# A change to a kernel

A Trainium2 kernel in raw Bass. Each change is traced through the code before it is run; then its result is given, and at the end why.

## The inputs

From the reference program:

~~~python
D_MODEL = 1024
BATCH = 1
SEQ = 256
DEPTH = 1
HEAD_DIM = 64
A_HEADS = 8
B_HEADS = 8
N_SELF_HEADS = A_HEADS + B_HEADS
W_A = A_HEADS * HEAD_DIM
W_B = B_HEADS * HEAD_DIM
MOBA_BLOCK = 256
MOBA_TOPK = 3
MOBA_Q_CHUNK = 64
Q_BLOCK = 128
DSA_KV_RANK = 256
IDX_HEADS = 8
IDX_DIM = 32
DSA_TOPK = 256
REL_BUCKETS = 32
REL_MAX_DIST = 128
X_HEADS = 4
W_X = X_HEADS * HEAD_DIM
MEM_LEN = 256
N_GROUPS = 4
EXPERTS_PER_GROUP = 8
N_EXPERTS = N_GROUPS * EXPERTS_PER_GROUP
EXPERT_TOPK = 2
D_EXPERT = 512
MOE_BLOCK = 256
EPS = 1e-6
NEG = -1e30
OFF_AQ = 0
OFF_AK = OFF_AQ + W_A
OFF_AV = OFF_AK + W_A
OFF_BQ = OFF_AV + W_A
OFF_CKV = OFF_BQ + W_B
OFF_IQ = OFF_CKV + DSA_KV_RANK
OFF_IK = OFF_IQ + IDX_HEADS * IDX_DIM
OFF_IW = OFF_IK + IDX_DIM
OFF_GA = OFF_IW + IDX_HEADS
OFF_GB = OFF_GA + D_MODEL
IN_COLS = OFF_GB + D_MODEL
kernel_name = 'hybrid_moba_dsa_hmoe_block'
_drawn_inputs = setup_inputs
def setup_inputs(seed: int = 0) -> dict:
    key = jax.random.key(seed)
    ks = jax.random.split(key, 26)
    def nrm(k, shape, scale):
        return jax.random.normal(k, shape, jnp.float32) * scale
    def gain(k, shape):
        return 1.0 + 0.02 * jax.random.normal(k, shape, jnp.float32)
    L = DEPTH
    return {
        'x': nrm(ks[0], (BATCH, SEQ, D_MODEL), 1.0),
        'mem': nrm(ks[1], (BATCH, MEM_LEN, D_MODEL), 1.0),
        'rel_bias': nrm(ks[2], (REL_BUCKETS, N_SELF_HEADS), 0.5),
        'final_norm': gain(ks[3], (D_MODEL,)),
        'norm_mix': gain(ks[4], (L, D_MODEL)),
        'w_in': nrm(ks[5], (L, D_MODEL, IN_COLS), D_MODEL ** -0.5),
        'ckv_norm': gain(ks[6], (L, DSA_KV_RANK)),
        'w_uk': nrm(ks[7], (L, DSA_KV_RANK, W_B), DSA_KV_RANK ** -0.5),
        'w_uv': nrm(ks[8], (L, DSA_KV_RANK, W_B), DSA_KV_RANK ** -0.5),
        'w_oa': nrm(ks[9], (L, W_A, D_MODEL), W_A ** -0.5),
        'w_ob': nrm(ks[10], (L, W_B, D_MODEL), W_B ** -0.5),
        'w_out': nrm(ks[11], (L, D_MODEL, D_MODEL), D_MODEL ** -0.5),
        'norm_x': gain(ks[12], (L, D_MODEL)),
        'mem_norm': gain(ks[13], (L, D_MODEL)),
        'wq_x': nrm(ks[14], (L, D_MODEL, W_X), D_MODEL ** -0.5),
        'wk_x': nrm(ks[15], (L, D_MODEL, W_X), D_MODEL ** -0.5),
        'wv_x': nrm(ks[16], (L, D_MODEL, W_X), D_MODEL ** -0.5),
        'wo_x': nrm(ks[17], (L, W_X, D_MODEL), W_X ** -0.5),
        'norm_moe': gain(ks[18], (L, D_MODEL)),
        'w_group': nrm(ks[19], (L, D_MODEL, N_GROUPS), D_MODEL ** -0.5),
        'b_group': nrm(ks[20], (L, N_GROUPS), 0.01),
        'w_router': nrm(ks[21], (L, D_MODEL, N_EXPERTS), D_MODEL ** -0.5),
        'b_router': nrm(ks[22], (L, N_EXPERTS), 0.01),
        'w1': nrm(ks[23], (L, N_EXPERTS, D_MODEL, D_EXPERT), D_MODEL ** -0.5),
        'w3': nrm(ks[24], (L, N_EXPERTS, D_MODEL, D_EXPERT), D_MODEL ** -0.5),
        'w2': nrm(ks[25], (L, N_EXPERTS, D_EXPERT, D_MODEL), D_EXPERT ** -0.5),
    }
def setup_inputs(seed=0):
    import zlib
    import numpy as np
    out = dict(_drawn_inputs(seed))
    spreads = {}
    factors = {'final_norm': 9.034,
     'ckv_norm': 4.828,
     'norm_x': 4.887,
     'mem_norm': 4.769,
     'b_group': 33.496,
     'b_router': 43.473,
     'norm_moe': 8.0}
    for name, (base, spread) in spreads.items():
        noise = np.random.default_rng([zlib.crc32(name.encode()), seed]).standard_normal(out[name].shape)
        drawn = base * np.exp(spread * noise) if base else spread * noise
        out[name] = jnp.asarray(drawn.astype(out[name].dtype))
    for name, factor in factors.items():
        out[name] = (out[name] * factor).astype(out[name].dtype)
    return out
~~~

## The kernel

This version passes the check below. Parts that the changes do not touch are left out, as marked.

~~~python
import math
from contextlib import ExitStack
import numpy as np
import concourse.bass as bass
from concourse import mybir
ALU = mybir.AluOpType
# ... lines 7 to 13 stand in the diff
TT = T // P
KD = D // P
# ... lines 16 to 18 left out
IDX_HEADS, IDX_DIM = 8, 32
# ... lines 20 to 25 left out
D_E = 512
# ... lines 27 to 35 left out
C_IK = C_IQ + IDX_HEADS * IDX_DIM
C_GA = C_IK + IDX_DIM + IDX_HEADS
C_GB = C_GA + D
SLOTS = 32
# ... lines 40 to 47 stand in the diff
UNROLL = 2
# ... lines 49 to 79 left out
CHUNKS = ["ckv_iq", "aq", "ak", "av", "kx_vx", "ga0", "ga1", "uk_uv", "bq", "gb0", "gb1",
          "oa", "ob", "out0", "out1", "qx_ox"]
LAST_JOB = {"ckv_iq": "ckv", "aq": "aq1", "ak": "ak1", "av": "av1", "kx_vx": "vm", "ga0": "ga1", "ga1": "ga3",
            "uk_uv": "vb1", "bq": "bq1", "gb0": "gb1", "gb1": "gb3", "oa": "oa3", "ob": "ob3", "out0": "out1",
# ... lines 84 to 99 stand in the diff
def is_w2(q):
    return q % MOE_CHUNKS >= 8
def moe_slot(q):
    return MOE_SLOTS[q % MOE_RING]
# ... lines 104 to 112 left out
def decoder_layer(nc, x, mem, rel_bias, final_norm, norm_mix, w_in, ckv_norm, w_uk, w_uv, w_oa, w_ob,
                  w_out, norm_x, mem_norm, wq_x, wk_x, wv_x, wo_x, norm_moe, w_group, b_group,
                  w_router, b_router, w1, w3, w2, consts, buckets, below, out):
    with ExitStack() as ctx:
        def sb(name, shape, dt=F32):
            return ctx.enter_context(nc.sbuf_tensor(name, shape, dt))
# ... lines 119 to 141 stand in the diff
        aqT, akT, kbT = (attn_data[:, 1, i * 1024:(i + 1) * 1024].rearrange("p (a b) -> p a b", a=4) for i in range(3))
        av = attn_data[:, 1, 3072:4096].rearrange("p (a b) -> p a b", a=TT)
# ... lines 144 to 151 left out
        vm = memory_kv_data[:, 512:1024].rearrange("p (a b) -> p a b", a=2)
# ... lines 153 to 156 left out
        w_ikw = sb("w_ikw", [P, KD, IDX_DIM + IDX_HEADS])
        w_rt = sb("w_rt", [P, KD, GROUPS + EXPERTS])
        b_rt = sb("b_rt", [P, GROUPS + EXPERTS])
        gain = sb("gain", [P, 5, KD])
# ... lines 161 to 186 left out
        ckvT = iqT
# ... lines 188 to 208 left out
        ps = ctx.enter_context(nc.psum_tensor("ps", [P, 8, 512], F32))
        turned = ps[:, 2:6, :].rearrange("p b (k t) -> p (b k) t", k=2)
# ... lines 211 to 223 left out
        rstd_set = [sem(f"rstd_set{t}") for t in range(TT)]
# ... lines 225 to 234 stand in the diff
        idx_done, relu_set, idx_added = sem("idx_done"), sem("relu_set"), sem("idx_added")
# ... lines 236 to 240 left out
        o_done, o_copied = sem("o_done"), sem("o_copied")
        gates_set = sem("gates_set")
        merged_set = sem("merged_set")
        resid_set = sem("resid_set")
# ... lines 245 to 270 left out
        def job_computed(eng, name):
            b, n = job(name)
            eng.wait_ge(proj_done[b], n)
            return ps[:, b, :]
        def job_evacuated(eng, name):
            b, n = job(name)
            eng.wait_ge(proj_free[b], n)
# ... lines 278 to 285 left out
        def weights(name):
            if name in ("iq", "ckv"):
                return "ckv_iq", halves("ckv_iq")[:, ("iq", "ckv").index(name)]
            if name in ("km", "vm"):
                return "kx_vx", halves("kx_vx")[:, ("km", "vm").index(name)]
            if name == "qx":
                return "qx_ox", halves("qx_ox")[:, 0]
            stem, i = name[:-1], int(name[-1])
            if stem in ("oa", "ob"):
# ... lines 295 to 310 stand in the diff
        def weights_landed(eng, name):
            if name == "ikw":
                eng.wait_ge(ikw_in, 16)
            elif name == "iq":
# ... lines 315 to 344 stand in the diff
                    dst = chunk(name)[:, at:at + n].rearrange("p (k n) -> p k n", n=src.shape[2])
                    sp.dma_start(dst, src).then_inc(slot_in[c % RING], 16)
# ... lines 347 to 351 left out
            sp.dma_start(gain[:, 0, :], norm_mix[0].rearrange("(p k) -> p k", k=KD)).then_inc(gain0_in, 16)
            sp.dma_start(halves("ckv_iq")[:, 0], cols(C_IQ, 256)).then_inc(iq_in, 16)
            sp.dma_start(w_ikw[:], cols(C_IK, IDX_DIM + IDX_HEADS)).then_inc(ikw_in, 16)
# ... lines 355 to 361 left out
            with nc.allow_non_contiguous_dma(reason="gains of 1024 numbers, once"):
                sp.dma_start(gain[:, 1, :], mem_norm[0].rearrange("(k p) -> p k", p=P)).then_inc(gain_in, 16)
            fill("aq", [cols(C_AQ, 512)])
            fill("ak", [cols(C_AK, 512)])
            with nc.allow_non_contiguous_dma(reason="gains of 1024 numbers, once"):
                sp.dma_start(gain[:, 2, :], norm_x[0].rearrange("(k p) -> p k", p=P)).then_inc(small_in, 16)
                sp.dma_start(gain[:, 4, :], norm_moe[0].rearrange("(k p) -> p k", p=P)).then_inc(small_in, 16)
                sp.dma_start(w_rt[:, :, 0:GROUPS], w_group[0].rearrange("(k p) n -> p k n", k=KD)).then_inc(small_in, 16)
            sp.dma_start(w_rt[:, :, GROUPS:], w_router[0].rearrange("(k p) n -> p k n", k=KD)).then_inc(small_in, 16)
# ... lines 371 to 397 left out
            def load(q, e0):
                e = e0 + (q // MOE_CHUNKS) * SHARE
                j = q % MOE_CHUNKS
                if j < 8:
                    src = (w1v, w3v)[j % 2][:, bass.ds(e, SHARE), (j // 2) * 2 * D_E:(j // 2 + 1) * 2 * D_E]
                else:
                    src = w2v[:, bass.ds(e, SHARE), (j - 8) * D:(j - 7) * D]
                s = moe_slot(q)
                dst = ring[s].rearrange("p (e n) -> p e n", e=SHARE)
                if j < 8:
                    sp.dma_start(dst, src).then_inc(slot_in[s], 16)
                else:
                    sp.dma_start(dst[:, :, 0:512], src[:, :, 0:512]).then_inc(slot_in[s], 16)
                    sp.dma_start(dst[:, :, 512:D], src[:, :, 512:D]).then_inc(right_in[s], 16)
# ... lines 412 to 425 left out
                load_part(r * TURNS + (TURNS - 1), (TURNS - 1) * per_turn, MOE_RING, TURN_CHUNKS)
# ... lines 427 to 434 stand in the diff
                else:
# ... lines 436 to 439 left out
            sp.dma_start(fgain, final_norm.rearrange("(a d) -> a d", a=1).to_broadcast([P, D])).then_inc(fgain_in, 16)
# ... lines 441 to 453 left out
        def _(pe):
            def turn(src, ready):
                for t in range(TT):
                    pe.wait_ge(ready[t], 1)
                    for b in range(4):
                        for k in range(2 * b, 2 * b + 2):
                            m = pe.transpose(turned[:, k, t * P:(t + 1) * P], src[:, t, k * P:(k + 1) * P], ident)
                        if t == TT - 1:
                            m.then_inc(turn_done, 1)
            def turn_residual(b):
                pe.wait_ge(resid_set, b + 1)
                for k in range(2 * b, 2 * b + 2):
# ... lines 466 to 476 stand in the diff
                if n > 1:
                    pe.wait_ge(proj_free[b], n - 1)
# ... lines 479 to 556 stand in the diff
                    q = 32 * h
# ... lines 558 to 560 left out
                m.then_inc(idx_done, 1)
# ... lines 562 to 568 stand in the diff
            turn(mem_sb, mem_scaled)
            job_evacuated(pe, "ckv")
            o = begin("ckvT")
            for r in range(2):
                for t in range(TT):
                    m = pe.transpose(o[:, r * T + t * P:r * T + (t + 1) * P],
# ... lines 575 to 584 stand in the diff
                        job_evacuated(pe, name)
                if n == 4:
                    for name in ("bq0", "bq1", "kb0", "kb1"):
# ... lines 588 to 596 left out
                m.then_inc(s_done, 1)
# ... lines 598 to 604 stand in the diff
# ... lines 605 to 607 left out
            def weigh(n):
# ... lines 609 to 617 left out
                c0 = (n % 4) * P
# ... lines 619 to 626 left out
            def latent():
# ... lines 628 to 665 stand in the diff
# ... lines 666 to 743 left out
            def expert_step(turn, u):
# ... lines 745 to 758 left out
                for q in range(8):
# ... lines 760 to 771 left out
                    value, _, per_turn, _ = moe_landed(u * MOE_CHUNKS + q)
# ... lines 773 to 823 left out
        def _(act):
            def square(src, n, t, junk, signal):
                return act.activation(junk, src, ACT.Square, accum_out=ssq[:, n, t:t + 1]).then_inc(signal, 1)
# ... lines 827 to 849 stand in the diff
            act.wait_ge(x_in[0], 16)
            square(x_sb[:, 0, :], 0, 0, xn[:, 0, :], squares[0])
# ... lines 852 to 866 stand in the diff
            act.activation(mem_sb[:, 0, :], mem_sb[:, 0, :], ACT.Copy, scale=rstd[:, 1, 0:1]).then_inc(mem_scaled[0], 1)
            act.wait_ge(gain_in, 16 * 2)
# ... lines 869 to 875 stand in the diff
            act.wait_ge(crstd_set, 1)
            for t in range(TT):
                m = act.activation(ckvn[:, t, :].rearrange("p (k q) -> p k q", k=2),
# ... lines 879 to 886 stand in the diff
            evacuates(m, "ckvT")
            def pair(buf, i):
                return buf[:, 2 * i:2 * i + 2, :].rearrange("p a b -> p (a b)")
            def by_rows(o):
                return o.rearrange("p (t n) -> p t n", t=TT)
# ... lines 892 to 901 stand in the diff
                    for t in range(TT):
                        seg = slice(0, P) if t == 0 else slice(P, 3 * P)
# ... lines 904 to 907 left out
            def copy_probT(n):
# ... lines 909 to 911 left out
# ... lines 912 to 918 stand in the diff
                o = job_computed(act, f"{branch}{i}")
                buf = ga if branch == "ga" else gb
                m = act.activation(pair(buf, i), o, ACT.Tanh, scale=0.5)
                evacuates(m, f"{branch}{i}")
            for n in range(9):
# ... lines 924 to 929 left out
                for i, name in enumerate(names):
                    if name[0] == "g":
                        gate_job(name[:2], int(name[2]))
                    elif name[0] == "b":
# ... lines 934 to 958 stand in the diff
                act.wait_ge(xmax_set, h + 1)
                for t in range(TT):
                    m = act.activation(xprob[:, h, t, :], ps[:, 2 + h, t * MEM:(t + 1) * MEM], ACT.Exp,
                                       scale=qscale[:, t:t + 1], bias=xnmax[:, h, t:t + 1],
                                       accum_out=xsum[:, h, t:t + 1])
                m.then_inc(xexp_set, 1)
            def cross_copy(h):
                act.wait_ge(xpT_done, h + 1)
                act.activation(xprobT[:, h].rearrange("p a b -> p (a b)"), ps[:, 6, :], ACT.Copy).then_inc(xpT_copied_a, 1)
# ... lines 968 to 975 left out
            for i in range(4):
                act.wait_ge(xturned, i + 1)
                act.activation(xT[:, 4 * (i % 2):4 * (i % 2) + 4, (i // 2) * P:(i // 2 + 1) * P],
                               ps[:, 2 + i, :].rearrange("p (k t) -> p k t", k=4), ACT.Copy).then_inc(xT_copied, 1)
# ... lines 980 to 982 left out
            act.activation(rlT[:, 0:P], ps[0:N_RT, 6, 0:P], ACT.Copy).then_inc(logitsT_copied, 1)
# ... lines 984 to 1020 left out
            act.activation(xn[:, 1, :], xn[:, 1, :], ACT.Copy, scale=rstd[:, 5, 1:2]).then_inc(out_set[1], 1)
        @block.vector
        def _(dve):
# ... lines 1024 to 1032 left out
            def square(src, n, junk):
                dve.tensor_tensor_reduce(junk, src, src, 1.0, 0.0, ALU.mult, ALU.add,
                                         ssq[:, n, 1:2]).then_inc(squares[1], 1)
# ... lines 1036 to 1051 stand in the diff
            square(x_sb[:, 1, :], 0, xn[:, 1, :])
# ... lines 1053 to 1073 stand in the diff
            dve.wait_ge(const_in, 16)
            job_evacuated(dve, "ikw")
            for b in range(2):
                dve.wait_ge(relu_set, b + 1)
                for h in range(4):
                    if b + h:
                        wait_marked()
                    for t in range(TT):
                        seg = slice(0, P) if t == 0 else slice(P, 3 * P)
                        first = const[:, K_CAUSAL:K_CAUSAL + 3 * P][:, seg]
                        m = dve.scalar_tensor_tensor(score[:, seg], relu4[:, h, seg], iw[:, t, 4 * b + h:4 * b + h + 1],
                                                     first if b + h == 0 else score[:, seg], ALU.mult, ALU.add)
                    if h < 3 or b == 1:
                        mark(m)
# ... lines 1088 to 1097 stand in the diff
                    m = dve.max(top8[:, t, :], score[:, segs[t]])
                mark(m)
                wait_marked()
                for t in range(TT):
# ... lines 1102 to 1112 stand in the diff
                dve.wait_ge(s_done, n + 1)
# ... lines 1114 to 1116 left out
                buf = logit[:, n % 2]
                dve.scalar_tensor_tensor(buf[:, :, P:3 * P], ps[:, b0:b0 + 2, P:3 * P], SCALE,
                                         bias[:, 2 * n:2 * n + 2, :], ALU.mult, ALU.add)
                dve.scalar_tensor_tensor(buf[:, :, 0:P], ps[:, b0:b0 + 2, 0:P], SCALE,
                                         bias[:, 2 * n:2 * n + 2, P:T], ALU.mult, ALU.add).then_inc(s_read, 1)
# ... lines 1122 to 1125 left out
                dve.tensor_reduce(nmax[:, n, 1:4:2], buf[:, :, P:3 * P], AX_X, ALU.max, negate=True).then_inc(max_set, 1)
            def normalise(n):
                dve.wait_ge(exp_set, n + 1)
                then(dve.reciprocal(erec[:, n, :], esum[:, n, :]))
                for h in range(2):
                    for t in range(TT):
                        m = dve.tensor_scalar(logit[:, n % 2, h, segs[t]], logit[:, n % 2, h, segs[t]],
                                              erec[:, n, 2 * h + t:2 * h + t + 1], None, ALU.mult)
                m.then_inc(prob_set, 1)
            def copy_probT(n):
                dve.wait_ge(probT_done, 2 * n + 2)
# ... lines 1137 to 1148 stand in the diff
                names = SLOT_JOBS[n]
                if n == 6:
                    dve.wait_ge(gates_set, 1)
                for i, name in enumerate(names):
                    if name[:2] == "oa":
# ... lines 1154 to 1169 stand in the diff
            for i in range(4):
                o = job_computed(dve, f"ob{i}")
# ... lines 1172 to 1182 stand in the diff
                job_evacuated(dve, name)
                dve.sem_inc(signal, 1)
            dve.wait_ge(small_in, 16 * 7)
            dve.tensor_tensor(w_rt[:], w_rt[:], gain[:, 4, :].unsqueeze(2).to_broadcast([P, KD, N_RT]),
                              ALU.mult).then_inc(router_set, 1)
# ... lines 1188 to 1197 stand in the diff
            dve.tensor_scalar(qscale[:], rstd[:, 2, :], SCALE, None, ALU.mult).then_inc(qscale_set, 1)
            dve.wait_ge(qscale_set, 1)
            def cross_max(h):
# ... lines 1201 to 1203 left out
                dve.tensor_tensor(xnmax[:, h, :], xnmax[:, h, :], qscale[:], ALU.mult).then_inc(xmax_set, 1)
# ... lines 1205 to 1314 left out
            for t in (1, 0):
                if t == 0:
                    dve.wait_ge(fsq, 1)
                dve.tensor_tensor(xn[:, t, :].rearrange("p (c n) -> p c n", c=2), ps[:, 2 * t:2 * t + 2, :],
                                  fgain.rearrange("p (c n) -> p c n", c=2), ALU.mult).then_inc(gained, 1)
            dve.wait_ge(gained, 2)
            dve.wait_ge(frstd_set, 1)
            dve.tensor_scalar(xn[:, 0, :], xn[:, 0, :], rstd[:, 5, 0:1], None, ALU.mult).then_inc(out_set[0], 1)
        @block.gpsimd
        def _(pool):
            steps = [0]
            def inverse_rms(n, t, width, signal):
                steps[0] += 1
                pool.tensor_scalar(var[:, n, t], ssq[:, n, t], 1.0 / width, EPS, ALU.mult, ALU.add).then_inc(pool_step, 1)
# ... lines 1329 to 1338 left out
            inverse_rms(4, slice(0, 2), RANK, crstd_set)
            def finish_gates(buf, branch):
                for i in range(4):
# ... lines 1342 to 1351 stand in the diff
                pool.wait_ge(fsq, t + 1)
                inverse_rms(5, slice(t, t + 1), D, frstd_set)
# ... lines 1354 to 1356 left out
# ... lines 1357 to 1363 stand in the diff
            for n, a in arrays.items()]
# ... lines 1365 to 1368 left out
~~~

## The check

Each version is built for the chip and then run in the instruction-level simulator with its race detector on. The run must end, and the outputs must be finite and agree with the reference within bounds. A version can fail by a data race, a semaphore race, a deadlock, NaN or inf, wrong values, a read of memory that it has not written, or a refusal by the build. The simulator fills memory that was never written with NaN and refuses most reads of bytes that still belong to an earlier tile.

## Change 1, to the kernel above

~~~diff
--- before.py
+++ after.py
@@ -7,7 +7,6 @@
 ACT = mybir.ActivationFunctionType
 AX_X = mybir.AxisListType.X
 F32 = mybir.dt.float32
-F32R = mybir.dt.float32r
 I32 = mybir.dt.int32
 P = 128
 T, D = 256, 1024
@@ -40,8 +39,8 @@
 SHARE = P // SLOTS
 STEPS = EXPERTS // SHARE
 ROUNDS = T // SLOTS
-RING = 3
-MOE_SLOTS = [6, 7, 1, 2, 3, 4, 5, 8, 0]
+RING = 6
+MOE_SLOTS = [4, 5, 6, 7, 0, 1, 2, 8, 3]
 MOE_RING = len(MOE_SLOTS)
 SLOT = 4096
 MOE_CHUNKS = 12
@@ -84,16 +83,8 @@
             "out1": "out3", "qx_ox": "xo3"}
 PARTS = {"uk_uv": 2, "kx_vx": 2, "qx_ox": 2}
 assert (len(CHUNKS) - 1) % RING == MOE_SLOTS[-1]
-SPLITS = (["iq", "ikw", "ckv", "aq0", "aq1", "ak0", "ak1", "av0", "av1", "km", "vm"] + [f"ga{i}" for i in range(4)]
-          + ["bq0", "bq1", "gb0", "gb1", "gb2", "oa0", "gb3", "oa1", "oa2", "oa3"]
-          + [f"ob{i}" for i in range(4)] + [f"out{i}" for i in range(4)] + ["qx"])
 SLOT_JOBS = [[], ["km", "vm"], ["ga0", "ga1"], ["ga2", "ga3"], ["bq0", "bq1"], ["gb0", "gb1"], ["gb2", "oa0"],
              ["gb3", "oa1"], ["oa2", "oa3"]]
-POOL_LOW = ("oa0", "oa1", "oa3", "ob1", "ob3", "out1")
-IKW = 4 * IDX_DIM + IDX_HEADS
-def low_parts(name):
-    by_pool = name in POOL_LOW
-    return by_pool, sum((n in POOL_LOW) == by_pool for n in SPLITS[:SPLITS.index(name) + 1])
 def landed(name):
     c = CHUNKS.index(name)
     return c % RING, 16 * sum(PARTS.get(CHUNKS[i], 1) for i in range(c % RING, c + 1, RING))
@@ -119,23 +110,13 @@
         def sem(name):
             return ctx.enter_context(nc.semaphore(name))
         slots_own = sb("slots_own", [P, RING, SLOT])
-        with ExitStack() as early:
-            def sb_early(name, shape):
-                return early.enter_context(nc.sbuf_tensor(name, shape, F32R))
-            o_parts = sb_early("o_parts", [P, 4, 4, T])
-            w_high = sb_early("w_high", [P, 2, 2048])
-            w_low = sb_early("w_low", [P, 2, 2048])
-        oA, oB = (o_parts[:, 0], o_parts[:, 1]), (o_parts[:, 2], o_parts[:, 3])
-        tT_high, tT_low = (o_parts[:, i:i + 2].rearrange("p a b t -> p (a b) t") for i in (0, 2))
-        slots_late = sb("slots_late", [P, 3, SLOT])
         attn_data = sb("attn_data", [P, 2, SLOT])
         x_sb = sb("x_sb", [P, TT, D])
         xn = sb("xn", [P, TT, D])
-        with ExitStack() as early:
-            h_high, h_low = (early.enter_context(nc.sbuf_tensor(f"h_{p}", [P, KD, T], F32R)) for p in ("high", "low"))
         slot_last = sb("slot_last", [P, SLOT])
-        ring = ([slots_own[:, i, :] for i in range(RING)] + [slots_late[:, i, :] for i in range(3)]
-                + [attn_data[:, i, :] for i in range(2)] + [slot_last[:]])
+        hT, tT = (slot_last[:, i * KD * T:(i + 1) * KD * T].rearrange("p (k t) -> p k t", k=KD) for i in range(2))
+        ring = ([slots_own[:, i, :] for i in range(RING)] + [attn_data[:, i, :] for i in range(2)] + [slot_last[:]])
+        oA, oB = sb("oA", [P, 4, T]), sb("oB", [P, 4, T])
         ga = sb("ga", [P, KD, T])
         gb = sb("gb", [P, KD, T])
         bias = attn_data[:, 0, :].rearrange("p (h c) -> p h c", h=2 * HEADS)
@@ -225,10 +206,7 @@
         xn_set = [sem(f"xn_set{t}") for t in range(TT)]
         mem_scaled = [sem(f"mem_scaled{t}") for t in range(TT)]
         turn_done = sem("turn_done")
-        h_high_set, h_low_set = sem("h_high_set"), sem("h_low_set")
-        split_high = sem("split_high")
-        low_set = (sem("low_set_v"), sem("low_set_p"))
-        o_split, merge_added, merge_high = sem("o_split"), sem("merge_added"), sem("merge_high")
+        scaled_a, scaled_v = sem("scaled_a"), sem("scaled_v")
         biasrow_done, biasrow_set = sem("biasrow_done"), sem("biasrow_set")
         proj_done = [sem(f"proj_done{i}") for i in range(2)]
         proj_free = [sem(f"proj_free{i}") for i in range(2)]
@@ -295,16 +273,6 @@
                 return stem, chunk(stem).rearrange("p (k n) -> p k n", k=4)[:, :, 256 * i:256 * i + 256]
             c = f"{stem}{i // 2}" if stem in ("ga", "gb", "out") else stem
             return c, w512(c)[:, :, 256 * (i % 2):256 * (i % 2) + 256]
-        def part(buf, name):
-            k, n = (KD, IKW) if name == "ikw" else weights(name)[1].shape[1:]
-            return buf[:, SPLITS.index(name) % 2, 0:k * n].rearrange("p (k n) -> p k n", k=k)
-        def pieces(name, buf):
-            dst = part(buf, name)
-            if name != "ikw":
-                return [(weights(name)[1], dst)]
-            keys = w_ikw[:, :, 0:IDX_DIM].unsqueeze(2).to_broadcast([P, KD, 4, IDX_DIM])
-            return [(keys, dst[:, :, 0:4 * IDX_DIM].rearrange("p k (j d) -> p k j d", j=4)),
-                    (w_ikw[:, :, IDX_DIM:], dst[:, :, 4 * IDX_DIM:])]
         def chunk_landed(eng, name):
             s, v = landed(name)
             eng.wait_ge(slot_in[s], v)
@@ -315,30 +283,16 @@
                 eng.wait_ge(iq_in, 16)
             else:
                 chunk_landed(eng, weights(name)[0])
-        def weights_split(eng, name):
-            by_pool, n = low_parts(name)
-            eng.wait_ge(low_set[by_pool], n)
-        def low_weights(eng, name):
-            eng.wait_ge(split_high, SPLITS.index(name) + 1)
-            for (src, low), (_, high) in zip(pieces(name, w_low), pieces(name, w_high)):
-                m = eng.tensor_tensor(low, src, high.bitcast(F32), ALU.subtract)
-            m.then_inc(low_set[low_parts(name)[0]], 1)
         w_in2, w_out2 = w_in[0], w_out[0]
         block = ctx.enter_context(nc.Block())
         @block.sync
         def _(sp):
             def cols(c0, n):
                 return w_in2.rearrange("(p k) n -> p k n", k=KD)[:, :, c0:c0 + n]
-            def chunk_done(name):
-                if name in SPLITS:
-                    weights_split(sp, SPLITS[SPLITS.index(name) - 1])
-                    weights_split(sp, name)
-                else:
-                    job_computed(sp, name)
             def fill(name, parts):
                 c = CHUNKS.index(name)
                 if c >= RING:
-                    chunk_done(LAST_JOB[CHUNKS[c - RING]])
+                    job_computed(sp, LAST_JOB[CHUNKS[c - RING]])
                 at = 0
                 for src in parts:
                     n = src.shape[1] * src.shape[2]
@@ -427,8 +381,8 @@
             for q in range(MOE_RING):
                 s = MOE_SLOTS[q]
                 if s < RING:
-                    chunk_done(LAST_JOB[[c for i, c in enumerate(CHUNKS) if i % RING == s][-1]])
-                elif s == 8 or s < 6:
+                    job_computed(sp, LAST_JOB[[c for i, c in enumerate(CHUNKS) if i % RING == s][-1]])
+                elif s == 8:
                     job_computed(sp, "qx")
                 elif s == 6:
                     sp.wait_ge(s_read, 8)
@@ -466,11 +420,10 @@
                     for t in range(TT):
                         m = pe.transpose(turned[:, k, t * P:(t + 1) * P], x_sb[:, t, k * P:(k + 1) * P], ident)
                 m.then_inc(turn_done, 1)
-            h = (h_high, h_low)
-            def h_ready(n):
+            def scaled_ready(n):
                 def ready(k):
                     if k % 2 == 0:
-                        pe.wait_ge(h_low_set, 4 * n + k // 2 + 1)
+                        pe.wait_ge((scaled_a, scaled_v)[k // 2 % 2], 2 * n + k // 4 + 1)
                 return ready
             def begin(name):
                 b, n = job(name)
@@ -479,78 +432,59 @@
                 return ps[:, b, :]
             def end(ins, name):
                 ins.then_inc(proj_done[job(name)[0]], 1)
-            def columns(name, w, src, blocks, width):
+            def columns(name, w, src, ready=None):
                 o = begin(name)
                 kk = w.shape[1]
-                for i, c in enumerate(blocks):
+                for i in range(2):
                     for k in range(kk):
-                        m = pe.matmul(o[:, i * width:(i + 1) * width], w[:, k, c * P:(c + 1) * P], src[:, k, :],
+                        if ready and i == 0:
+                            ready(k)
+                        m = pe.matmul(o[:, i * T:(i + 1) * T], w[:, k, i * P:(i + 1) * P], src[:, k, :],
                                       start=(k == 0), stop=(k == kk - 1))
                 end(m, name)
-                return m
-            def rows(name, w, src, tiles, c0, n):
+            def rows(name, w, src, tiles, c0, n, ready=None):
                 o = begin(name)
                 kk = w.shape[1]
                 for i, t in enumerate(tiles):
                     for k in range(kk):
+                        if ready and i == 0:
+                            ready(k)
                         m = pe.matmul(o[:, i * n:(i + 1) * n], src[:, k, t * P:(t + 1) * P], w[:, k, c0:c0 + n],
                                       start=(k == 0), stop=(k == kk - 1))
                 end(m, name)
-                return m
-            def split_columns(name, src, ready=None):
-                o = begin(name)
-                weights_split(pe, name)
-                wh, wl = part(w_high, name), part(w_low, name)
-                kk = wh.shape[1]
-                for i in range(2):
-                    for k in range(kk):
-                        if ready and i == 0:
-                            ready(k)
-                        c = slice(i * P, i * P + P)
-                        for j, (w, x_) in enumerate(((wh, src[0]), (wh, src[1]), (wl, src[0]))):
-                            m = pe.matmul(o[:, i * T:(i + 1) * T], w[:, k, c], x_[:, k, :],
-                                          start=(k + j == 0), stop=(k == kk - 1 and j == 2))
-                end(m, name)
-            def split_rows(name, src, ready=None):
-                o = begin(name)
-                weights_split(pe, name)
-                wh, wl = part(w_high, name), part(w_low, name)
-                for t in range(TT):
-                    for k in range(KD):
-                        if ready and t == 0:
-                            ready(k)
-                        for j, (w, x_) in enumerate(((wh, src[0]), (wl, src[0]), (wh, src[1]))):
-                            m = pe.matmul(o[:, t * 256:(t + 1) * 256], x_[:, k, t * P:(t + 1) * P], w[:, k, :],
-                                          start=(k + j == 0), stop=(k == KD - 1 and j == 2))
-                end(m, name)
+            def projection(name, src, by_rows=False, ready=None):
+                weights_landed(pe, name)
+                w = weights(name)[1]
+                if by_rows:
+                    rows(name, w, src, range(TT), 0, 256, ready)
+                else:
+                    columns(name, w, src, ready)
             pe.wait_ge(ident_in, 16)
             turn(xn, xn_set)
             pe.wait_ge(tab_in, 48)
             m = pe.matmul(ps[0:2 * HEADS, 7, 0:3 * P], rel_sb[:], one_hot, start=True, stop=True)
             m.then_inc(biasrow_done, 1)
+            weights_landed(pe, "iq")
+            w = weights("iq")[1]
             o = begin("iq")
-            wh, wl = part(w_high, "iq"), part(w_low, "iq")
-            for j, (w, x_) in enumerate(((wh, h_high), (wl, h_high), (wh, h_low))):
-                if j == 1:
-                    weights_split(pe, "iq")
+            hT_ready = scaled_ready(0)
+            for k in range(KD):
+                hT_ready(k)
+                for i in range(2):
+                    m = pe.matmul(o[:, i * T:(i + 1) * T], w[:, k, i * P:i * P + P], hT[:, k, :],
+                                  start=(i + k == 0), stop=(k == KD - 1), skip_group_check=True)
+            end(m, "iq")
+            weights_landed(pe, "ikw")
+            o = begin("ikw")
+            keys = w_ikw[:, :, 0:IDX_DIM]
+            for j in range(4):
                 for k in range(KD):
-                    if k % 2 == 0 and j != 1:
-                        pe.wait_ge((h_high_set, None, h_low_set)[j], k // 2 + 1)
-                    for i in range(2):
-                        m = pe.matmul(o[:, i * T:(i + 1) * T], w[:, k, i * P:i * P + P], x_[:, k, :],
-                                      start=(i + k + j == 0), stop=(k == KD - 1 and j == 2), skip_group_check=True)
-            end(m, "iq")
-            o = begin("ikw")
-            weights_split(pe, "ikw")
-            wh, wl = part(w_high, "ikw"), part(w_low, "ikw")
-            for k in range(KD):
-                for j, (w, x_) in enumerate(((wh, h_high), (wh, h_low), (wl, h_high))):
-                    pe.matmul(o[:, 0:T], w[:, k, 0:P], x_[:, k, :], start=(k + j == 0), stop=(k == KD - 1 and j == 2))
+                    pe.matmul(o[32 * j:32 * j + 32, 0:T], keys[:, k, :], hT[:, k, :],
+                              start=(k == 0), stop=(k == KD - 1))
             for t in range(TT):
                 for k in range(KD):
-                    for j, (w, x_) in enumerate(((wh, h_high), (wl, h_high), (wh, h_low))):
-                        m = pe.matmul(o[:, T + 8 * t:T + 8 * t + 8], x_[:, k, t * P:(t + 1) * P], w[:, k, P:IKW],
-                                      start=(k + j == 0), stop=(k == KD - 1 and j == 2))
+                    m = pe.matmul(o[:, T + 8 * t:T + 8 * t + 8], hT[:, k, t * P:(t + 1) * P], w_ikw[:, k, IDX_DIM:],
+                                  start=(k == 0), stop=(k == KD - 1))
             end(m, "ikw")
             def index_logits(b):
                 for h in range(4):
@@ -562,7 +496,7 @@
             job_evacuated(pe, "iq")
             job_evacuated(pe, "ikw")
             index_logits(0)
-            split_rows("ckv", h)
+            projection("ckv", hT, by_rows=True)
             pe.wait_ge(relu_set, 1)
             index_logits(1)
             pe.wait_ge(relu_set, 2)
@@ -575,10 +509,9 @@
                                      ckvn[:, t, r * P:(r + 1) * P], ident)
             end(m, "ckvT")
             for name in ("aq0", "aq1", "ak0", "ak1"):
-                split_columns(name, h)
-            split_rows("av0", h)
-            split_rows("av1", h)
-            pe.wait_ge(h_low_set, 8)
+                projection(name, hT)
+            projection("av0", hT, by_rows=True)
+            projection("av1", hT, by_rows=True)
             def scores(n):
                 if n == 0:
                     for name in ("aq0", "aq1", "ak0", "ak1"):
@@ -598,7 +531,7 @@
             def turn_probs(n):
                 pe.wait_ge(prob_set, n + 1)
                 if n >= 1:
-                    pe.wait_ge(o_split, n)
+                    pe.wait_ge(o_copied, n)
                 for h in range(2):
                     if n >= 1:
                         pe.wait_ge((probT_copied_a, probT_copied_v)[h], n)
@@ -628,38 +561,40 @@
                 job_evacuated(pe, "ckvT")
                 chunk_landed(pe, "uk_uv")
                 w = chunk("uk_uv")[:, 0:2048].rearrange("p (a k n) -> p a k n", a=2, k=2)
-                columns("kb0", w[:, 0], ckvT, (0, 1), T)
-                columns("kb1", w[:, 0], ckvT, (2, 3), T)
+                columns("kb0", w[:, 0, :, 0:256], ckvT)
+                columns("kb1", w[:, 0, :, 256:512], ckvT)
                 rows("vb0", w[:, 1], ckvT, (0,), 0, 512)
                 rows("vb1", w[:, 1], ckvT, (1,), 0, 512)
             for n in range(9):
                 if n == 4:
                     latent()
                 if n == 6:
-                    pe.wait_ge(o_split, 4)
+                    pe.wait_ge(o_copied, 4)
                 for name in SLOT_JOBS[n]:
                     if name == "vm":
-                        split_rows(name, (tT_high, tT_low))
+                        projection(name, tT, by_rows=True)
+                    elif name == "km":
+                        projection(name, tT, ready=scaled_ready(1))
                     else:
-                        split_columns(name, {"oa": oA, "km": (tT_high, tT_low)}.get(name[:2], h))
+                        projection(name, oA if name[:2] == "oa" else hT)
                 if n >= 1:
                     turn_probs(n - 1)
                 if n < 8:
                     scores(n)
                 if n >= 1:
                     weigh(n - 1)
-            pe.wait_ge(o_split, 8)
+            pe.wait_ge(o_copied, 8)
             for i in range(4):
-                split_columns(f"ob{i}", oB)
+                projection(f"ob{i}", oB)
             def merged_ready(k):
                 if k % 2 == 0:
                     pe.wait_ge(merged_set, k // 2 + 1)
             for i in range(4):
-                split_rows(f"out{i}", h, merged_ready if i == 0 else None)
+                projection(f"out{i}", ga, by_rows=True, ready=merged_ready if i == 0 else None)
                 if i:
                     turn_residual(i - 1)
             turn_residual(3)
-            split_columns("qx", (tT_high, tT_low), h_ready(2))
+            projection("qx", tT, ready=scaled_ready(2))
             wo = chunk("qx_ox")[:, 2048:4096].rearrange("p (k n) -> p k n", k=2)
             for name in ("qx", "km", "vm"):
                 job_evacuated(pe, name)
@@ -827,23 +762,11 @@
             def scaled(src, n, t):
                 return act.activation(xn[:, t, :].rearrange("p (k q) -> p k q", k=KD),
                                       src.rearrange("p (q k) -> p k q", k=KD), ACT.Copy, scale=rstd[:, n, t:t + 1])
-            def split_turned(n, b, g, high):
+            def scale_turned(n, b, g, dst):
                 act.wait_ge(turn_done, 4 * n + b + 1)
                 for k in range(2 * b, 2 * b + 2):
-                    m = act.activation(high[:, k, :], turned[:, k, :], ACT.Copy, scale=gain[:, g, k:k + 1])
-                m.then_inc(h_high_set, 1)
-            def split_weights(u):
-                name = SPLITS[u]
-                weights_landed(act, name)
-                if u >= 2:
-                    job_computed(act, SPLITS[u - 2])
-                for src, dst in pieces(name, w_high):
-                    m = act.activation(dst, src, ACT.Copy)
-                m.then_inc(split_high, 1)
-            def after(name):
-                u = SPLITS.index(name) + 2
-                if u < len(SPLITS):
-                    split_weights(u)
+                    m = act.activation(dst[:, k, :], turned[:, k, :], ACT.Copy, scale=gain[:, g, k:k + 1])
+                m.then_inc(scaled_a, 1)
             def copy_job(name, dst, src=None):
                 o = job_computed(act, name)
                 evacuates(act.activation(dst, o if src is None else src(o), ACT.Copy), name)
@@ -852,15 +775,11 @@
             act.wait_ge(rstd_set[0], 1)
             scaled(x_sb[:, 0, :], 0, 0).then_inc(xn_set[0], 1)
             act.wait_ge(gain0_in, 16)
-            split_weights(0)
-            for b in range(4):
-                split_turned(0, b, 0, h_high)
-            split_weights(1)
+            for b in (0, 2):
+                scale_turned(0, b, 0, hT)
             act.wait_ge(mem_in, 16)
             square(mem_sb[:, 0, :], 1, 0, junk[:, 0:4, :].rearrange("p a b -> p (a b)"), squares[0])
             copy_job("iq", iqT[:].rearrange("p a b -> p (a b)"))
-            after("iq")
-            after("ikw")
             act.wait_ge(idx_done, 1)
             act.activation(relu4, ps[:, 2:6, 0:3 * P], ACT.Relu).then_inc(relu_set, 1)
             act.wait_ge(rstd_set[0], 2)
@@ -869,7 +788,6 @@
             o = job_computed(act, "ckv")
             for t in range(TT):
                 square(o[:, t * RANK:(t + 1) * RANK], 4, t, junk[:, 4 + t, :], csq_done)
-            after("ckv")
             act.wait_ge(idx_done, 2)
             act.wait_ge(idx_added, 1)
             act.activation(relu4, ps[:, 2:6, 0:3 * P], ACT.Relu).then_inc(relu_set, 1)
@@ -879,8 +797,8 @@
                                    o[:, t * RANK:(t + 1) * RANK].rearrange("p (q k) -> p k q", k=2),
                                    ACT.Copy, scale=rstd[:, 4, t:t + 1])
             evacuates(m, "ckv")
-            for b in range(4):
-                split_turned(1, b, 1, tT_high)
+            for b in (0, 2):
+                scale_turned(1, b, 1, tT)
             o = job_computed(act, "ckvT")
             for r in range(2):
                 m = act.activation(ckvT[:, r, :], o[:, r * T:(r + 1) * T], ACT.Copy, scale=gain_c[:, r:r + 1])
@@ -892,10 +810,8 @@
             for name, buf in (("aq", aqT), ("ak", akT)):
                 for i in range(2):
                     copy_job(f"{name}{i}", pair(buf, i))
-                    after(f"{name}{i}")
             for i in range(2):
                 copy_job(f"av{i}", av[:, :, 256 * i:256 * i + 256], by_rows)
-                after(f"av{i}")
             def exps(n):
                 act.wait_ge(max_set, n + 1)
                 for h in range(2):
@@ -912,7 +828,7 @@
                 act.activation(probT[:, n % 2, 0, :], ps[:, 6, 0:3 * P], ACT.Copy).then_inc(probT_copied_a, 1)
             def copy_o(n):
                 act.wait_ge(o_done, n + 1)
-                dst = (oA if n < 4 else oB)[0][:, n % 4, :]
+                dst = (oA if n < 4 else oB)[:, n % 4, :]
                 act.activation(dst.rearrange("p (t c) -> p t c", t=TT), ps[:, 6:8, 3 * P:4 * P],
                                ACT.Copy).then_inc(o_copied, 1)
             def gate_job(branch, i):
@@ -934,25 +850,14 @@
                         copy_job(name, pair(bqT, i))
                     elif name in ("km", "vm"):
                         copy_job(name, (kmT if name == "km" else vm).rearrange("p a b -> p (a b)"))
-                    if i == 0:
-                        after(name)
                 if n >= 1:
                     copy_probT(n - 1)
                     copy_o(n - 1)
-                if names:
-                    after(names[1])
                 if n < 8:
                     exps(n)
-            for i in range(4):
-                after(f"ob{i}")
-                act.wait_ge(merge_added, i + 1)
-                act.activation(pair(h_high, i), pair(ga, i), ACT.Copy).then_inc(merge_high, 1)
             act.wait_ge(small_in, 16 * 7)
-            for i in range(4):
-                after(f"out{i}")
-                if i:
-                    split_turned(2, i - 1, 2, tT_high)
-            split_turned(2, 3, 2, tT_high)
+            for b in (0, 2):
+                scale_turned(2, b, 2, tT)
             square(x_sb[:, 0, :], 2, 0, xn[:, 0, :], squares[0])
             copy_job("qx", qxT[:].rearrange("p a b -> p (a b)"))
             def cross_exp(h):
@@ -1036,16 +941,11 @@
             def scaled(src, n):
                 return dve.tensor_scalar(xn[:, 1, :].rearrange("p (k q) -> p k q", k=KD),
                                          src.rearrange("p (q k) -> p k q", k=KD), rstd[:, n, 1:2], None, ALU.mult)
-            def split_turned(i, b, g, high, low):
-                dve.wait_ge(h_high_set, 4 * i + b + 1)
+            def scale_turned(n, b, g, dst):
+                dve.wait_ge(turn_done, 4 * n + b + 1)
                 for k in range(2 * b, 2 * b + 2):
-                    m = dve.scalar_tensor_tensor(low[:, k, :], turned[:, k, :], gain[:, g, k:k + 1],
-                                                 high[:, k, :].bitcast(F32), ALU.mult, ALU.subtract)
-                m.then_inc(h_low_set, 1)
-            def after(name):
-                u = SPLITS.index(name) + 2
-                if u < len(SPLITS) and SPLITS[u] not in POOL_LOW:
-                    low_weights(dve, SPLITS[u])
+                    m = dve.tensor_scalar(dst[:, k, :], turned[:, k, :], gain[:, g, k:k + 1], None, ALU.mult)
+                m.then_inc(scaled_v, 1)
             dve.memset(half[:], -0.5).then_inc(half_set, 1)
             dve.memset(wanted[:], -TAKEN)
             dve.wait_ge(x_in[1], 16)
@@ -1053,21 +953,17 @@
             dve.wait_ge(rstd_set[1], 1)
             scaled(x_sb[:, 1, :], 0).then_inc(xn_set[1], 1)
             dve.wait_ge(gain0_in, 16)
-            low_weights(dve, SPLITS[0])
-            for b in range(4):
-                split_turned(0, b, 0, h_high, h_low)
-            low_weights(dve, SPLITS[1])
+            for b in (1, 3):
+                scale_turned(0, b, 0, hT)
             dve.wait_ge(tab_in, 48)
             dve.wait_ge(biasrow_done, 1)
             dve.tensor_tensor(bias_rows, ps[0:2 * HEADS, 7, 0:3 * P], below_sb, ALU.add).then_inc(biasrow_set, 1)
             dve.wait_ge(mem_in, 16)
             square(mem_sb[:, 1, :], 1, junk[:, 4:8, :].rearrange("p a b -> p (a b)"))
-            after("iq")
             o = job_computed(dve, "ikw")
             dve.tensor_copy(ikT[:], o[:, 0:T])
             evacuates(dve.tensor_scalar(iw[:], o[:, T:T + 16].rearrange("p (t h) -> p t h", t=TT),
                                         IDX_HEADS ** -0.5 * IDX_DIM ** -0.5, None, ALU.mult), "ikw")
-            after("ikw")
             dve.wait_ge(rstd_set[1], 2)
             dve.tensor_scalar(mem_sb[:, 1, :], mem_sb[:, 1, :], rstd[:, 1, 1:2], None, ALU.mult).then_inc(mem_scaled[1], 1)
             dve.wait_ge(gain_in, 16 * 2)
@@ -1088,10 +984,9 @@
                     else:
                         m.then_inc(idx_added, 1)
                         dve.wait_ge(idx_added, 1)
-                        after("ckv")
             wait_marked()
-            for b in range(4):
-                split_turned(1, b, 1, tT_high, tT_low)
+            for b in (1, 3):
+                scale_turned(1, b, 1, tT)
             segs = (slice(0, P), slice(P, 3 * P))
             for i in range(TOPK // 8):
                 for t in range(TT):
@@ -1102,11 +997,7 @@
                     m = dve.match_replace(score[:, segs[t]], top8[:, t, :], score[:, segs[t]], TAKEN)
                 mark(m)
                 wait_marked()
-                if i % 2:
-                    after(("aq0", "aq1", "ak0", "ak1")[i // 2])
             then(dve.tensor_scalar(unpicked[:], score[:], TAKEN / 2, NEG, ALU.is_gt, ALU.mult))
-            after("av0")
-            after("av1")
             def logits(n):
                 if n == 0:
                     dve.wait_ge(bias_in, 16)
@@ -1137,12 +1028,6 @@
                 if n >= 2:
                     dve.wait_ge(o_done, n - 1)
                 dve.tensor_copy(probT[:, n % 2, 1, :], ps[:, 7, 0:3 * P]).then_inc(probT_copied_v, 1)
-            def split_o(n):
-                dve.wait_ge(o_copied, n + 1)
-                high, low = oA if n < 4 else oB
-                dve.tensor_tensor(low[:, n % 4, :].rearrange("p (t c) -> p t c", t=TT), ps[:, 6:8, 3 * P:4 * P],
-                                  high[:, n % 4, :].bitcast(F32).rearrange("p (t c) -> p t c", t=TT),
-                                  ALU.subtract).then_inc(o_split, 1)
             def pair(buf, i):
                 return buf[:, 2 * i:2 * i + 2, :].rearrange("p a b -> p (a b)")
             for n in range(9):
@@ -1154,16 +1039,10 @@
                         o = job_computed(dve, name)
                         part_a = pair(ga, int(name[2]))
                         evacuates(dve.tensor_tensor(part_a, o, part_a, ALU.mult), name)
-                    if i == 0:
-                        after(name)
                 if n >= 1:
                     copy_probT(n - 1)
                 if n < 8:
                     logits(n)
-                if n >= 1:
-                    split_o(n - 1)
-                if names:
-                    after(names[1])
                 if n < 8:
                     normalise(n)
             dve.wait_ge(gates_set, 2)
@@ -1172,11 +1051,7 @@
                 evacuates(dve.tensor_tensor(pair(gb, i), o, pair(gb, i), ALU.mult), f"ob{i}")
                 job_evacuated(dve, f"ob{i}")
                 job_evacuated(dve, f"oa{i}")
-                dve.tensor_tensor(pair(ga, i), pair(ga, i), pair(gb, i), ALU.add).then_inc(merge_added, 1)
-                after(f"ob{i}")
-                dve.wait_ge(merge_high, i + 1)
-                dve.tensor_tensor(pair(h_low, i), pair(ga, i), pair(h_high, i).bitcast(F32),
-                                  ALU.subtract).then_inc(merged_set, 1)
+                dve.tensor_tensor(pair(ga, i), pair(ga, i), pair(gb, i), ALU.add).then_inc(merged_set, 1)
             def add_residual(name, part_x, signal, shaped=lambda o: o):
                 o = job_computed(dve, name)
                 evacuates(dve.tensor_tensor(part_x, shaped(o), part_x, ALU.add), name)
@@ -1188,10 +1063,9 @@
             for i in range(4):
                 add_residual(f"out{i}", x_sb[:, :, 256 * i:256 * i + 256], resid_set,
                              lambda o: o.rearrange("p (t n) -> p t n", t=TT))
-                after(f"out{i}")
-                if i:
-                    split_turned(2, i - 1, 2, tT_high, tT_low)
-            split_turned(2, 3, 2, tT_high, tT_low)
+                if i == 2:
+                    scale_turned(2, 1, 2, tT)
+            scale_turned(2, 3, 2, tT)
             square(x_sb[:, 1, :], 2, xn[:, 1, :])
             for t in range(TT):
                 dve.wait_ge(rstd_set[t], 3)
@@ -1342,10 +1216,7 @@
                     job_evacuated(pool, f"{branch}{i}")
                 pool.tensor_scalar(buf[:], buf[:], 0.5, 0.5, ALU.mult, ALU.add).then_inc(gates_set, 1)
             finish_gates(ga, "ga")
-            for name in POOL_LOW:
-                low_weights(pool, name)
-                if name == "oa3":
-                    finish_gates(gb, "gb")
+            finish_gates(gb, "gb")
             of_d_model(2)
             of_d_model(3)
             for t in range(TT):
@@ -1357,7 +1228,7 @@
 def kernel(**inputs):
     import concourse.bacc as bacc
     from concourse.bass_utils import run_bass_kernel_spmd
-    nc = bacc.Bacc("TRN2", target_bir_lowering=False, num_devices=1)
+    nc = bacc.Bacc("TRN2", target_bir_lowering=False, num_devices=1, dynamic_dma_scratch_size=1024)
     arrays = {name: np.ascontiguousarray(inputs[name]) for name in NAMES}
     arrays["consts"], arrays["buckets"], arrays["below"] = shape_constants()
     args = [nc.dram_tensor(f"in_{n}", a.shape, mybir.dt.from_np(a.dtype), kind="ExternalInput").ap()
~~~

### Trace

1. Hunks in the diff's order.
 - Constants: `F32R` goes. `RING` becomes 6, `MOE_SLOTS` changes, and `SPLITS`, `POOL_LOW`, `IKW` and `low_parts` go.
 - Buffers: the early overlays (`o_parts`, `w_high`, `w_low`, `h_high`, `h_low`) go. `slots_own` has six slots, `hT` and `tT` are views of `slot_last`, and `oA` and `oB` are new.
 - Semaphores: the split semaphores give way to `scaled_a` and `scaled_v`.
 - Sync queue: `fill` and the MoE refill wait on `job_computed`.
 - PE: `columns`, `rows` and `projection` run in plain fp32. `iq` and `ikw` are rewritten, `pe.wait_ge(h_low_set, 8)` is removed, and `o_split` becomes `o_copied`.
 - ACT and DVE: each scales two of the four turned banks. All weight splitting and `split_o` go, and the merge is one add.
 - Pool: only `finish_gates(gb, "gb")` remains of the loop.
 - Build: `dynamic_dma_scratch_size=1024`.

2. Ring arithmetic. There are 16 chunks, so the assert computes 15 % 6 = 3, and `MOE_SLOTS[-1]` is 3. Fill 6 (`ga1`) waits on `ckv`, fill 7 on `aq1`, 8 on `ak1`, 9 on `av1`, 10 on `vm`, 11 on `ga1`, 12 on `ga3`, 13 on `vb1`, 14 on `bq1` and 15 on `gb1`. Each of those jobs precedes the first use of the new chunk in PE order; for example `vm` runs at n=1 and `gb2` at n=6. No cycle appears.

3. MoE refills. Slot 4 last held chunk 10, giving `gb3`; slot 5 held 11, giving `oa3`; slot 0 held 12 (`ob3`); slot 1 held 13 (`out1`); slot 2 held 14 (`out3`); slot 3 held 15 (`xo3`). Slot 8 waits for `qx`, the last reader of `tT`. The Sync order 4,5,6,7,0,1,2,8,3 follows the order in which those jobs finish.

4. Space. The old layout had 48 KiB of own slots, 48 KiB of overlaid late slots and 16 KiB of `slot_last`. The new one has 96 plus 16 KiB, and `oA` and `oB` add 4 KiB each, so growth is 8,192 bytes. The scratch argument asks for 1,024 bytes; the Trainium skill gives 16 KiB as the SWDGE descriptor carveout. If the argument sizes that carveout, 15,360 bytes come back. The printed DMAs are on the Sync queue. `hT` and `tT` take 2,048 fp32 elements each, exactly the 4,096 of `slot_last`.

5. `iq` and `ikw`. For `iq`, only i=0, k=0 has `start`; the i=1 columns find their bits clear and overwrite. For `ikw`, the four key groups write partitions 32j to 32j+31, columns 0 to 255, each with its own start in its own quadrant. The `iw` groups start afterwards and clear bits in that bank, but the key groups are already complete and data is kept. All 128 partitions of `ikT` are produced.

6. Semaphore values for scaling. For n=0, `scaled_ready` asks `scaled_a` 1, `scaled_v` 1, `scaled_a` 2, `scaled_v` 2. ACT increments for b=0,2 and DVE for b=1,3, so this matches. For n=1 it asks 3 and 4, for n=2 it asks 5 and 6. Each semaphore has a single incrementing engine, hence no semaphore race here.

7. First turn. `turned` spans banks 2 to 5, with k=2b and 2b+1 in bank 2+b. ACT reads banks 2 and 4; DVE reads 3 and 5. `iq` waits for all four scalings before `index_logits(0)` can write those banks. Closed by `hT_ready(k)`.

8. Second turn. `pe.wait_ge(relu_set, 2)` precedes `turn(mem_sb, mem_scaled)`, so the bank writes are ordered after the relus. ACT then reads banks 2 and 4 and DVE banks 3 and 5 with `scale_turned(1, b, 1, tT)`. What keeps PE off those banks until the reads end? The old line was `pe.wait_ge(h_low_set, 8)` directly before `scores`. It is gone. Its replacement is `ready=scaled_ready(1)` on `km`.

9. Position of that replacement. `SLOT_JOBS[0]` is empty, so at n=0 PE goes straight to `scores(0)`. `km` is in `SLOT_JOBS[1]`, after `scores(0)`. DVE's `logits` reads scores from `ps[:, b0:b0+2]`. Projections go through `proj_done`, two banks returned as `ps[:, b, :]`, and banks 6 and 7 hold the turned probabilities, so `b0` is 2 or 4; the lines that set it are left out. Either pair contains one bank that DVE scales, 3 or 5.

10. Can another wait order DVE's read before `scores(0)`? `scores(0)` waits for `aq0`, `aq1`, `ak0` and `ak1` to be evacuated; all four are `copy_job` calls on ACT. ACT's own scalings precede them on its queue, which settles banks 2 and 4. Between `scale_turned(1, ...)` and those copies ACT waits on `turn_done`, `proj_done` and the pool's `crstd_set`, but not on DVE. DVE's scaling follows its second index loop and a `wait_marked()`. The earlier `idx_added` increment precedes it. No later DVE increment printed reaches PE or ACT before `scores(0)`.

11. Size of the window. PE has `ckvT`, four column projections and two row projections between the turn and `scores(0)`, so in time DVE is probably done first. That is timing rather than a semaphore. The Trainium skill says any two engines touching the same bank and quadrant must be semaphore-guarded. Lines 588 to 596, the body of `scores`, are left out; the printed lines contain no such wait.

12. `scores(1)` follows `km`, whose `ready` waits `scaled_v` 3 and 4. Only `scores(0)` is exposed.

13. Attention tail. `turn_probs(n)` waits `o_copied` n, so banks 6 and 7 are not rewritten during `copy_o`. `oA` is complete at `o_copied` 4, before `oa0`; `oB` at 8, before `ob0`.

14. Merge. `out0` waits `merged_set` 1 to 4, incremented after each `ga` pair is added; `ga` is ordered by the `oa` evacuations. On DVE, `scale_turned(2, 1, 2, tT)` after `out2` needs `turn_done` 10, which PE issues after `out2` and which needs only `resid_set` 2. No cycle results. Pool's `finish_gates` supplies `gates_set` 2 before the `gb` multiplication.

15. Weighing. Ring, space, semaphore counts and deadlock candidates hold. The remaining fault is the removed wait: DVE's read of a turned bank for the memory and PE's `scores(0)` write to it have no printed ordering. The forecast is a data race in PSUM, held with reserve because the body of `scores` is left out and the timing gap is wide.

Verdict before the run: it fails with a data race (chance of passing: 40 in 100).

### Result

The version failed with a data race.

~~~text
PsumBankConflict: PSUM bank conflict (core 0): PE WRITE(ps) and the earlier DVE READ(ps) both use PSUM bank 3, partitions 0-31, and nothing orders them: the earlier instruction is DVE instruction #33 and engine PE is only synchronized with DVE instructions through #23.
Prior Instruction I-2955 : DVE TensorScalarPtr out=[dt.float32@slot_last_set+2816:[[4096, 128], [1, 256]]] in=[dt.float32@ps_set+1792:[[4096, 128], [1, 256]], dt.float32@gain_set+11:[[40, 128], [1, 1]]] op0=AluOpType.mult reverse0=False op1=AluOpType.bypass reverse1=False apply_transpose=False is_tensor_scalar_addr=False is_scalar_tensor_tensor=False is_tensor_tensor_scan=False negate_second_output=False  update:S[scaled_v]++1
Current Instruction I-1064 :  PE Matmult out=[dt.float32@ps_set+1536:[[4096, 128], [1, 128]]] in=[dt.float32@attn_data_set+529408:[[8192, 64], [1, 128]], dt.float32@attn_data_set+528384:[[8192, 64], [1, 128]]] start_tensor_calc=True stop_tensor_calc=True tile_size=(64, 128) tile_position=(64, 0) 
~~~

## Trying a fix

Steps 8 to 11 found this fault. DVE instruction #33 reads `ps` at 1792, bank 3, for `scale_turned(1, 1, 1, tT)` with k=3; PE, synchronized only through #23, writes at 1536 in `scores(0)`, same bank. A repair must supply `scaled_v` at 4 before `scores(0)`, where `h_low_set` stood.

~~~diff
--- before.py
+++ after.py
@@ -513,4 +513,5 @@
             projection("av0", hT, by_rows=True)
             projection("av1", hT, by_rows=True)
+            pe.wait_ge(scaled_v, 4)
             def scores(n):
                 if n == 0:
~~~

Count 4 on `scaled_v` covers both DVE scalings of each of the first two turns, so banks 3 and 5 are read before `scores(0)`. ACT's reads of banks 2 and 4 precede its `aq0` copy. DVE needs only `turn_done` 6 and 8 and earlier signals, so no cycle appears, and DVE alone increments `scaled_v`. No space is added. A second fault hidden by the first, in the merge or the left-out lines, is the remaining risk. Chance of passing: 88 in 100.

The patched version failed with a data race.

~~~text
RaceCondition: Single-core race (core 0)
READ(x_sb) without proper synchronization with prior op WRITE(x_sb) which is DVE instruction #171, but this READ is only synchronized with DVE instructions through #168.
Prior Instruction I-3199 : DVE TensorTensor wait:S[proj_done1]>=19 out=[dt.float32@x_sb_set+768:[[2048, 128], [1024, 2], [1, 256]]] in=[dt.float32@ps_set+512:[[4096, 128], [1, 512]], dt.float32@x_sb_set+768:[[2048, 128], [1024, 2], [1, 256]]] op=AluOpType.add  update:S[proj_free1]++1
Current Instruction I-2739 : ACT Activation out=[dt.float32@xn_set:[[2048, 128], [1, 1024]], dt.float32@ssq_set+4:[[12, 128], [1, 1]]] in=[dt.float32@x_sb_set:[[2048, 128], [1, 1024]], 0, 1, 0] func=ActivationFunctionType.Square  update:S[squares0]++1
~~~

### A second try, on top of the first

The bank conflict is gone; a fault that it hid now shows. ACT's `square(x_sb[:, 0, :], 2, 0, ...)` reads all of `x_sb[:, 0, :]`, while DVE #171 adds `out3` at column 768. ACT is synchronized only through #168, the `out2` add; #169 and #170 are the two operations of `scale_turned(2, 1, 2, tT)`. The change left ACT b=0,2, so its last wait is `turn_done` 4 * 2 + 2 + 1 = 11, which PE sends after `resid_set` 3. The old `split_turned(2, 3, ...)` waited for 12, which follows `resid_set` 4. A repair must order the fourth add before the square. Waiting for `turn_done` 12 there restores that order. DVE's square needs nothing, since its own `scale_turned(2, 3, ...)` waits for 12.

~~~diff
--- before.py
+++ after.py
@@ -860,4 +860,5 @@
             for b in (0, 2):
                 scale_turned(2, b, 2, tT)
+            act.wait_ge(turn_done, 12)
             square(x_sb[:, 0, :], 2, 0, xn[:, 0, :], squares[0])
             copy_job("qx", qxT[:].rearrange("p a b -> p (a b)"))
~~~

PE sends `turn_done` 12 in `turn_residual(3)`, after `resid_set` 4, so every column of `x_sb` is added before ACT squares it. PE reaches that increment without anything that ACT does later, because the `qx` projection comes afterwards, so no deadlock arises. The three turns of four increments give exactly 12. What remains is a further ordering that the old `h_high_set` waits gave between ACT and DVE in left-out lines. Chance of passing: 84 in 100.

The patched version passed the check.

The run confirms that both orderings together suffice; the patched version was not run on a chip. The second run showed the first wait closing the bank conflict, and the second wait was tried only on top of it. The patch cures both faults and keeps the plain fp32 projections and the split scaling. ACT's square now also waits for PE's last residual transposes; `act.wait_ge(resid_set, 4)` in the same place would order it behind the adds alone. The first try's "must supply `scaled_v` at 4" is too strict. Count 3 already marks the end of DVE's reads of bank 3. If `b0` is 2 for n=0, as the message suggests, `scores(0)` writes only banks 2 and 3, and `km` waits for 4 before `scores(1)`. A wait for 3 was not run, and the lines that set `b0` are left out.

## Why change 1 failed

Two rules decide it. By the Trainium skill's PSUM page, two engines on one bank and quadrant need a semaphore between them. Before the change `pe.wait_ge(h_low_set, 8)` supplied it.

A wait orders a reader only behind what its count implies: ACT's square reads all 1,024 columns of `x_sb[:, 0, :]`, so it needs the fourth add. ACT's old wait for the last residual bank gave that by implication.

On a chip an overlap in the bank would raise `PSUM_COLLISION` or spoil `tT`; whether PE, seven jobs later, ever overlaps DVE is not run.

The trace in hindsight. Steps 8 to 10 decided the first race: the wait removed before `scores`, its replacement on `km`, and ACT-only evacuations.

Step 10 is false in "Between `scale_turned(1, ...)` and those copies ACT waits on ... `crstd_set`": that wait stands before the scaling.

Step 15 is false in "The remaining fault is the removed wait": the second run showed another race, on `x_sb`. Step 14 checked the `turn_done` counts of the residual turn for a cycle only, not for what ACT's square reads. The patched version passes with both waits.

Step 9 rested on the left-out `b0`; the message's bank 3 fits 2. Step 11's timing was a guess.

To carry over. When a change splits work between two engines and moves or drops waits, check for each later PSUM writer or reader of the shared data that waits, direct or through other engines, together with queue order still cover both engines' halves, including orderings that the old last-piece wait gave by implication.
